# A change to a kernel

A Trainium2 kernel in raw Bass. Each change is traced through the code before it is run; then its result is given, and at the end why.

## The inputs

From the reference program:

~~~python
D_MODEL = 1024
BATCH = 1
SEQ = 256
DEPTH = 1
N_META = 16
ATTN_HEADS = 4
ATTN_HEAD_DIM = 64
ATTN_VALUE_DIM = 2 * ATTN_HEAD_DIM
ATTN_WIDTH = ATTN_HEADS * ATTN_VALUE_DIM
CONV_WIDTH = D_MODEL - ATTN_WIDTH
CONV_K = 3
MIX_WIDTH = ATTN_WIDTH + CONV_WIDTH
IN_PROJ_WIDTH = 3 * ATTN_WIDTH + 3 * CONV_WIDTH
N_EXPERTS = 16
EC_CAPACITY_FACTOR = 2
D_FF_EXPERT = 2 * D_MODEL
ROPE_THETA = 10000.0
Q_BLOCK = 128
NORM_EPS = 1e-6
N_BRANCHES = 4
BRANCH_WIDTH = 512
D_FF = 4 * D_MODEL
DN_HEADS = 4
DN_HEAD_DIM = 128
DN_CONV = 4
DN_CHUNK = 64
MLA_HEADS = 4
MLA_Q_RANK = 256
MLA_KV_RANK = 128
MLA_NOPE = 128
MLA_ROPE = 64
MLA_V = 128
MLA_QK_DIM = MLA_NOPE + MLA_ROPE
SG_GROUPS = 4
SG_GROUP_DIM = 128
SG_CHUNK = 128
FOX_HEADS = 4
FOX_HEAD_DIM = 128
D_IN = sum(IN_SPLITS)
_drawn_inputs = setup_inputs
def setup_inputs(seed=0):
    out = dict(first_inputs(seed))
    for name, value in second_inputs(seed + 1).items():
        if name != "x":
            out[name + "_2"] = value
    return out
def setup_inputs(seed=0):
    import zlib
    import numpy as np
    out = dict(_drawn_inputs(seed))
    spreads = {}
    factors = {'lambda_q1': 8.0,
     'attn_subln_g': 3.729,
     'ffn_norm_g': 3.964,
     'mla_q_norm_g_2': 6.351,
     'mla_kv_norm_g_2': 3.432,
     'mla_qk_q_g_2': 6.075,
     'mla_qk_k_g_2': 6.016,
     'fox_q_norm_g_2': 4.181,
     'fox_k_norm_g_2': 4.613,
     'dn_out_norm_g_2': 3.466,
     'sg_v_norm_g_2': 4.938,
     'sg_b_s_2': 3.411}
    for name, (base, spread) in spreads.items():
        noise = np.random.default_rng([zlib.crc32(name.encode()), seed]).standard_normal(out[name].shape)
        drawn = base * np.exp(spread * noise) if base else spread * noise
        out[name] = __import__('jax').numpy.asarray(drawn.astype(out[name].dtype))
    for name, factor in factors.items():
        out[name] = (out[name] * factor).astype(out[name].dtype)
    return out
~~~

## The kernel

This version passes the check below. Parts that the changes do not touch are left out, as marked.

~~~python
from contextlib import ExitStack
from itertools import cycle
import numpy as np
import concourse.bass as bass
from concourse import mybir
F32 = mybir.dt.float32
F32R = mybir.dt.float32r
I32 = mybir.dt.int32
ALU = mybir.AluOpType
ACT = mybir.ActivationFunctionType
AX = mybir.AxisListType.X
P = 128
D = 1024
L = 272
NM = 16
NE = 16
CAP = 34
EPS = 1e-6
# ... lines 19 to 24 stand in the diff
W_N1, W_CONV, W_DT, W_ALOG, W_OUTG, W_QN, W_KVN, W_QG, W_KG = 0, 8, 56, 60, 64, 65, 67, 68, 260
W_SGB, W_FQ, W_FK, W_FB, W_QGC, W_KGC, W_SGG = 452, 456, 457, 458, 462, 463, 470
NW2 = 982
TWO_PI = 6.283185307179586
C1 = 6.28125
C2 = float(np.float32(0.0019350051879882812))
C3 = TWO_PI - C1 - C2
V_MIXG, V_CONV, V_SUB, V_LAM, V_WR = 0, 8, 20, 21, 277
# ... lines 33 to 48 left out
def constants():
    c = np.zeros((P, NCST), np.float32)
    c[:, C_ID:C_ID + 128] = np.eye(P)
    c[:, C_ONE:C_ONE + 128] = 1.0
    for m in range(P):
        if m % 64 < 32:
            c[m + 32, C_ROT + m] = -1.0
        else:
            c[m - 32, C_ROT + m] = 1.0
    inv = (np.float32(10000.0) ** (-np.arange(0, 64, 2, dtype=np.float32) / np.float32(64))).astype(np.float32)
# ... lines 59 to 65 stand in the diff
    j, i = np.arange(P)[:, None], np.arange(P)[None, :]
    k[:, K_TRIC:K_TRIC + 128] = (j <= i) & (j // 64 == i // 64)
    k[:, K_TRI:K_TRI + 128] = j <= i
    k[:, K_ONE:K_ONE + 128] = 1.0
    k[:, K_BLK:K_BLK + 128] = j // 64 == i // 64
    k[:64, K_SEL:K_SEL + 128] = 1.0
    k[64:, K_SEL + 128:K_SEL + 256] = 1.0
    for n in range(6):
        s = 1 << n
        k[:, K_LEV + 128 * n:K_LEV + 128 * n + 128] = (i // s % 2 == 1) & (j // s == i // s - 1)
    k[:, K_MB + 128:K_MB + 256] = np.where(i <= j, 0.0, -1e30)
    k[:, K_INV:K_INV + 32] = (np.float32(10000.0) ** (-np.arange(0, 64, 2, dtype=np.float32) / np.float32(64)))[None, :]
# ... lines 78 to 88 left out
    def mark(self, name, *event, by=1):
        self.count[name] = self.count.get(name, 0) + by
        if not self.final:
            assert event not in self.value, event
        self.value[event] = (name, self.count[name])
        return self.sem(name), by
    def at(self, *event):
        if not self.final:
            return None, 0
        name, n = self.value[event]
        return self.sem(name), n
    def now(self, name):
        return self.sem(name), self.count.get(name, 0)
# ... lines 102 to 104 left out
    def wait_ge(self, sem, value):
        if sem is not None and self.reached.get(sem.name, 0) < value:
            self.e.wait_ge(sem, value)
            self.reached[sem.name] = value
class Rehearsal:
    def then_inc(self, sem, by):
        return self
# ... lines 112 to 116 left out
    def wait_ge(self, sem, value):
        return self
# ... lines 119 to 124 left out
        before, self.held[bank] = self.held.get(bank), tile
        self.where[tile] = bank
        return before
    def of(self, *tile):
        return self.where.get(tile, 0)
def bc(ap, axis, n):
    a = ap.unsqueeze(axis)
    shape = list(a.shape)
    shape[axis] = n
    return a.broadcast_to(shape)
# ... lines 135 to 138 left out
        def sb(name, col, cols, dt=F32):
            return nc.alloc_sbuf_tensor_at("sb_" + name, [P, cols], dt, offset=base + 4 * col)[:, :]
        self.cst = cst = sb("cst", 0, NCST)
        self.vec = vec = sb("vec", 992, 416)
        self.gbc = sb("gbc", 1408, 1024)
        hx = 2432
        self.H = sb("H", hx, 3072).rearrange("p (t d) -> p t d", t=3)
# ... lines 146 to 151 left out
        self.ident = cst[:, C_ID:C_ID + 128]
# ... lines 153 to 157 left out
        self.wr = vec[:, V_WR:V_WR + 128].rearrange("p (k c) -> p k c", k=8)
# ... lines 159 to 165 left out
        self.ss, self.rs, self.mhalf = small(4), small(4), small(16)
# ... lines 167 to 171 left out
        self.rt, self.m8 = small(12), small(8)
# ... lines 173 to 185 left out
        at = [ring0]
# ... lines 187 to 194 left out
        at[0] = ring0 + 2048 * (WH_SLOT + 2)
# ... lines 196 to 207 left out
        at[0] = mix0
        self.qraw, self.t1, self.t2 = take("qraw", 2 * L, 2), take("t1", 2 * L, 2), take("t2", 2 * L, 2)
        at[0] = ar0
        self.XN = take("XN", 3072, 3)
# ... lines 212 to 222 left out
        at[0] = ar0
        self.XG = take("XG", 8 * 576, 8)
        self.S = sb("S", at[0], 2 * NE * CAP, F32R).rearrange("p (a b c) -> p a b c", a=2, b=NE)
        at[0] += 2 * NE * CAP
        self.GA, self.GT = take("GA", 256, 2), take("GT", 256, 2)
        at[0] = ar0 + 6272
# ... lines 229 to 232 left out
        self.lg, self.af, self.ps = take("lg", 48, 3), take("af", 48, 3), take("ps", 48, 3)
        assert at[0] <= nc_top
        hi = sb("XNhi", xn0, 2048, F32R).rearrange("p (t c) -> p t c", t=2)
        lo = [sb("XNlo0", xn0 + 2048, 1024, F32R), sb("XNlo1", hx + 2048, 1024, F32R)]
        self.XNp = [[hi[:, ti, :] for ti in range(2)], lo]
        at[0] = ring0
# ... lines 239 to 248 left out
        self.raw = [sb(f"raw{r}", raw0 + 1024 * r, 1024) for r in range(RAW)]
        at[0] = raw0 + 1024 * RAW
        KW = take("KW", NK2 + NW2)
        self.KW, self.KT, self.VW = KW, KW[:, 0:NK2], KW[:, NK2:NK2 + NW2]
        at[0] = ring0 + 2048 * WP_SLOT
# ... lines 254 to 312 left out
        at[0] = big0
# ... lines 314 to 320 left out
        at[0] = big0 + 16384 + 4 * 256
# ... lines 322 to 328 left out
        w, hi, lo = (v.rearrange("p (k c) -> p k c", k=8) for v in (self.ring[i], self.wh[j % 5], self.ring_lo[i]))
# ... lines 330 to 333 left out
        at = (0, 2048, 2048, 0)[i] + m * 256
# ... lines 335 to 349 left out
def pe_program(pe, m, sig, banks):
    e, at, mark = pe.e, sig.at, sig.mark
    PS, ident = m.PS, m.ident
    def room(bank, *tile):
        before = banks.put(bank, *tile)
# ... lines 355 to 358 left out
    for ti, (c0, n) in enumerate(TT):
        for half in range(2):
# ... lines 361 to 365 left out
            ins.then_inc(*mark("pe_turn", "in", "hnT1", ti, half))
# ... lines 367 to 370 left out
    def proj(tile, bank, j):
        b = room(bank, *tile)
        hi = m.first_piece(j)[1]
# ... lines 374 to 376 left out
        hi, lo = first(j)
        for k in range(8):
            e.matmul(PS[:, b, 0:L], lo[:, k, :], m.hnp[0][:, k, :], start=False, stop=False)
        for ti in range(3):
            for half in range(2):
                pe.wait_ge(*at("hn lo", ti, half))
# ... lines 383 to 390 left out
    for ti in range(3):
        for half in range(2):
            pe.wait_ge(*at("hn hi", ti, half))
# ... lines 394 to 397 left out
    for ti, (c0, n) in enumerate(TT):
# ... lines 399 to 413 left out
    def scores(u):
        ti, h = divmod(u, 4)
        c0, n = TT[ti]
        for i in range(2):
# ... lines 418 to 421 left out
            rows = slice(64 * i, 64 * i + 64)
            e.matmul(PS[0:n, b, 0:L], m.qT[rows, h, c0:c0 + n], m.kT[rows, h, :], start=True, stop=True).then_inc(*mark("pe_attn", "in", "s", u, i))
    def turn_probs(u):
        ti, h = divmod(u, 4)
# ... lines 426 to 431 left out
    def values(u):
        ti, h = divmod(u, 4)
# ... lines 434 to 438 left out
        for kt, (k0, kn) in enumerate(TT):
# ... lines 440 to 442 left out
    def turn_out(ti):
        c0, n = TT[ti]
        b = room(5 if ti < 2 else 4, "oT", ti)
        pe.wait_ge(*at("o normed", ti))
        for h in range(4):
            ins = e.transpose(PS[:, b, h * 128:h * 128 + n], m.O[0:n, ti, h * 128:h * 128 + 128], ident[0:n, 0:n])
# ... lines 449 to 462 left out
    def out_tile(ti, db, bank):
        c0, n = TT[ti]
        b = room(bank, "wo", ti, db)
        for m4 in range(4):
            pe.wait_ge(*at("out", "conv", 3 * m4 + 2))
        pe.wait_ge(*at("out", "oT", ti))
        for c in range(8):
            pe.wait_ge(*at("w", 12 + c // 2))
            w = m.ring[ring_slot(12 + c // 2)]
# ... lines 472 to 485 stand in the diff
    turn_out(2)
    c0, n = TT[2]
    b = room(5, "wo2")
    pe.wait_ge(*at("out", "oT", 2))
    for c in range(4):
        for g in range(4):
            ch, db = 4 * (g % 2) + c, g // 2
            w = m.ring[ring_slot(12 + ch // 2)]
            o = (ch % 2) * 1024 + db * 512
# ... lines 495 to 515 stand in the diff
        pe.wait_ge(*at("aff", ti))
        ins = e.transpose(PS[0:16, b, c0:c0 + n], m.af[0:n, ti, :], ident[0:n, 0:n])
    ins.then_inc(*mark("pe_out", "in", "affT"))
    b = room(7, "ranksT")
    pe.wait_ge(*at("ranks"))
    for ti, (c0, n) in enumerate(TT[:2]):
        ins = e.transpose(PS[0:n, b, ti * 16:ti * 16 + 16], m.aT[0:16, c0:c0 + n], ident[0:16, 0:16])
    ins.then_inc(*mark("pe_out", "in", "ranksT"))
    misc = cycle((5, 6, 7))
    def gather(c):
        for half in range(2):
            b = room((4, 6)[c % 2] + half, "xg", c, half)
            for ti in range(2):
                pe.wait_ge(*at("xn hi", ti))
                pe.wait_ge(*at("xn lo", ti))
                pe.wait_ge(*at("slots", half, ti))
                for q in range(2):
                    ins = e.matmul(PS[:, b, 0:272], m.XNp[q][ti][:, c * 128:c * 128 + 128], m.S[:, ti, 8 * half:8 * half + 8, :],
                                   start=(ti == 0 and q == 0), stop=(ti == 1 and q == 1))
            ins.then_inc(*mark("pe_moe", "in", "xg", c, half))
# ... lines 536 to 556 left out
        for ti in range(2):
# ... lines 558 to 560 left out
    def scatter(p):
# ... lines 562 to 564 left out
        for db in range(2):
            for ti in range(2):
                b = room(next(misc), "sc", p, ti, db)
                e.matmul(PS[:, b, :], m.GT[:, ti, :], m.Y[:, db * 512:db * 512 + 512], start=True, stop=True).then_inc(*mark("pe_moe", "in", "sc", p, ti, db))
# ... lines 569 to 626 left out
        hi, lo = (x.rearrange("p (k c) -> p k c", k=8) for x in piece(n))
# ... lines 628 to 676 left out
    for ti in range(2):
# ... lines 678 to 699 left out
    for ti in range(2):
# ... lines 701 to 705 left out
        for ti in range(2):
# ... lines 707 to 797 left out
    for ti in range(2):
        pe.wait_ge(*at("kg", ti))
    eight(lambda r: m.KG[:, r // 4, r % 4, :], lambda r: m.XT[:, r, :], "W", 0)
    for c in range(4):
        ti, r0 = c // 2, 64 * (c % 2)
        rows = slice(r0, r0 + 64)
# ... lines 804 to 834 left out
        for ti in range(2):
# ... lines 836 to 845 left out
        for ti in range(2):
# ... lines 847 to 865 left out
        fox, h, ti = UNITS[u]
# ... lines 867 to 882 left out
        ti = UNITS[u][2]
# ... lines 884 to 889 left out
        fox, h, ti = UNITS[u]
# ... lines 891 to 933 left out
        for db in range(2):
# ... lines 935 to 963 left out
def act_program(act, m, sig, banks, t):
    e, at, mark, now = act.e, sig.at, sig.mark, sig.now
    PS, H = m.PS, m.H
# ... lines 967 to 973 left out
    for ti, (c0, n) in enumerate(TT):
        act.wait_ge(*at("x", ti))
        act.wait_ge(*now("act_norm"))
        e.activation(m.junk[0:n, :], H[0:n, ti, :], ACT.Square, accum_out=m.ss[0:n, ti:ti + 1]).then_inc(*mark("act_norm", "ss1", ti))
    def first_hi(j):
        w, hi, lo = m.first_piece(j)
# ... lines 980 to 985 left out
    def rows_hi(ti):
        c0, n = TT[ti]
        for half in range(2):
            k4 = slice(4 * half, 4 * half + 4)
            act.wait_ge(*at("out", "hnT1", ti, half))
            e.copy(m.hnp[0][:, k4, c0:c0 + n], m.hnT[:, k4, c0:c0 + n]).then_inc(*mark("act_norm", "hn hi", ti, half))
# ... lines 992 to 997 left out
    for n in range(8):
# ... lines 999 to 1005 left out
        if n == 3:
# ... lines 1007 to 1011 left out
            e.activation(m.l3, m.l2, ACT.Exp).then_inc(*mark("act_norm", "lambda exps"))
    for ti, (c0, n) in enumerate(TT):
# ... lines 1014 to 1020 left out
    def turned_probs(u):
# ... lines 1022 to 1027 left out
        e.copy(m.AT[:, u % 2, 0:2, 0:n], src).then_inc(*mark("act_attn", "AT half", u))
# ... lines 1029 to 1059 left out
    def square(ti):
        n = TT[ti][1]
        act.wait_ge(*at("in", "conv", 11))
        act.wait_ge(*now("act_out"))
        e.activation(m.junk[0:n, :], H[0:n, ti, :], ACT.Square, accum_out=m.ss[0:n, ti:ti + 1]).then_inc(*mark("act_out", "ss2", ti))
    def normed_hi(ti):
        act.wait_ge(*at("xn2", ti))
        act.wait_ge(*at("in", "o", 2))
        e.copy(m.XNp[0][ti], m.XN[:, ti, :]).then_inc(*mark("act_out", "xn hi", ti))
    def normed_turned(ti):
        c0, n = TT[ti]
        b = banks.of("hnT2", ti, 0)
        act.wait_ge(*at("in", "hnT2", ti, 0))
        src = PS[:, b, :].rearrange("p (k c) -> p k c", k=4)[:, :, 0:n]
        e.copy(m.hnT[:, 0:4, c0:c0 + n], src).then_inc(*mark("act_out", "out", "hnT2", ti, 0))
    act.wait_ge(*at("out", "wo", 0, 0))
    act.wait_ge(*at("out", "wo", 0, 1))
    act.wait_ge(*at("cos"))
    square(0)
    normed_hi(0)
    b = banks.of("wo2")
    act.wait_ge(*at("in", "wo2"))
    act.wait_ge(*at("in", "oT", 2))
    for g in range(1, 4):
        e.copy(m.O[0:NM, g - 1, :], PS[32 * g:32 * g + NM, b, :]).then_inc(*mark("act_out", "wo2 quarter", g))
# ... lines 1085 to 1101 stand in the diff
    e.dma_start(m.gbc, t["gbc"][1]).then_inc(*mark("ld_gbc", "gbc", 1, by=16))
    def hi(n):
        if n < P_END:
            act.wait_ge(*at("raw", raw_turn(n)))
            if n >= WR:
                act.wait_ge(*at(*piece_done(n - WR)))
            e.copy(m.wp_hi[n % WR], m.raw[raw_turn(n) % RAW]).then_inc(*mark("act_split", "hi", n))
    for c in range(8):
# ... lines 1110 to 1140 left out
    for ti in range(2):
        for db in range(2):
            act.wait_ge(*at("out", "sc", 7, ti, db))
        row_sums(H[:, ti, :], m.fr[:, ti:ti + 1], "h", ti)
    e.dma_start(m.SW, t["sgw"]).then_inc(*mark("ld_sgw", "sgw", by=16))
    for ti in range(2):
# ... lines 1147 to 1172 left out
        for ti in range(2):
# ... lines 1174 to 1191 left out
    e.activation(m.spa, m.spa, ACT.Exp, scale=-1.0).then_inc(*mark("act_gdn", "sp exp"))
    act.wait_ge(*at("out", "nat", 0, 1))
    e.activation(m.beta, m.MS[:, :, 452:456], ACT.Exp, scale=-1.0).then_inc(*mark("act_gdn", "beta exp"))
    act.wait_ge(*at("kw2"))
    e.activation(m.ea, m.VW[:, W_ALOG:W_ALOG + 4], ACT.Exp).then_inc(*mark("act_gdn", "ea"))
    act.wait_ge(*at("sp one"))
    e.activation(m.spa, m.spa, ACT.Ln).then_inc(*mark("act_gdn", "sp ln"))
    for ti in range(2):
        act.wait_ge(*at("in", "N", ti, 0))
        e.copy(m.N[:, ti, 0:4, :], PS[:, banks.of("N", ti, 0), :].rearrange("p (g c) -> p g c", g=4)).then_inc(*mark("act_gdn", "out", "N", ti, 0))
    for ti in range(2):
# ... lines 1203 to 1208 left out
    e.activation(m.eg, m.GC[:, 0:8], ACT.Exp).then_inc(*mark("act_gdn", "eg"))
    act.wait_ge(*at("ed"))
    e.activation(m.ed, m.ed, ACT.Exp).then_inc(*mark("act_gdn", "ed exp"))
# ... lines 1212 to 1218 left out
    for ti in range(2):
# ... lines 1220 to 1227 left out
    for ti in range(2):
# ... lines 1229 to 1232 left out
    for ti in range(2):
# ... lines 1234 to 1241 left out
    for ti in range(2):
# ... lines 1243 to 1318 left out
    for c in range(4):
        rows = slice(64 * (c % 2), 64 * (c % 2) + 64)
# ... lines 1321 to 1328 left out
        for ti in range(2):
# ... lines 1330 to 1336 left out
        for ti in range(2):
# ... lines 1338 to 1351 left out
        e.activation(S_, S_, ACT.Exp, bias=m.sr[:, o:o + 1], scale=1.0, accum_out=m.sr[:, o + 1:o + 2]).then_inc(*mark("act_attn2", "score exp", u))
# ... lines 1353 to 1359 left out
        fox, h, ti = UNITS[u]
# ... lines 1361 to 1421 left out
    for k in range(8):
        act.wait_ge(*at("in", "h2", k // 2))
        act.wait_ge(*at("in", "h2o", 1, 1))
        e.mul(m.hT[0][:, k, :], PS[:, banks.of("h2", k // 2), 256 * (k % 2):256 * (k % 2) + 256],
              m.vec[:, V_N2 + k:V_N2 + k + 1]).then_inc(*mark("act_norm2", "h2 hi", k))
# ... lines 1427 to 1443 left out
    for db in range(2):
        for ti in range(2):
            act.wait_ge(*at("out", "ff2", ti, db))
            e.dma_start(t["out"][:, ti, db * 512:db * 512 + 512], H[:, ti, db * 512:db * 512 + 512]).then_inc(*mark("st_out", "stored", ti, db, by=16))
# ... lines 1448 to 1466 left out
def dve_program(dve, m, sig, banks, t):
    e, at, mark, now = dve.e, sig.at, sig.mark, sig.now
    PS, H = m.PS, m.H
    mhalf, kk, rr, ang = m.mhalf, m.kk, m.rr, m.ang
    e.memset(mhalf, -0.5).then_inc(*mark("dve_norm", "mhalf"))
    for ti, (c0, n) in enumerate(TT):
        rs = m.rs[0:n, ti:ti + 1]
        dve.wait_ge(*at("ss1", ti))
        e.tensor_scalar(rs, m.ss[0:n, ti:ti + 1], 1.0 / D, EPS, ALU.mult, ALU.add).then_inc(*mark("dve_norm", "ms1", ti))
        dve.wait_ge(*at("rs1", ti))
        e.tensor_scalar(m.XN[0:n, ti, :], H[0:n, ti, :], rs, None, ALU.mult).then_inc(*mark("dve_norm", "xn1", ti))
    dve.wait_ge(*at("vec"))
    for ti, (c0, n) in enumerate(TT):
        for half in range(2):
            dve.wait_ge(*at("in", "hnT1", ti, half))
            src = PS[:, banks.of("hnT1", ti, half), :].rearrange("p (k c) -> p k c", k=4)[:, :, 0:n]
            g = bc(m.vec[:, V_MIXG + half * 4:V_MIXG + half * 4 + 4], 2, n)
            e.tensor_tensor(m.hnT[:, half * 4:half * 4 + 4, c0:c0 + n], src, g, ALU.mult).then_inc(*mark("dve_norm", "out", "hnT1", ti, half))
    def first_lo(j):
        w, hi, lo = m.first_piece(j)
        dve.wait_ge(*at("first hi", j))
        e.tensor_tensor(lo, w, hi.bitcast(F32), ALU.subtract).then_inc(*mark("dve_first", "first lo", j))
    first_lo(0)
    for ti, (c0, n) in enumerate(TT):
        for half in range(2):
            hn, hi, lo = (v[:, half * 4:half * 4 + 4, c0:c0 + n] for v in (m.hnT, *m.hnp))
            dve.wait_ge(*at("hn hi", ti, half))
            e.tensor_tensor(lo, hn, hi.bitcast(F32), ALU.subtract).then_inc(*mark("dve_norm", "hn lo", ti, half))
# ... lines 1495 to 1498 left out
    e.tensor_copy(m.posf, m.posi).then_inc(*mark("dve_norm", "posf"))
    dve.wait_ge(*now("dve_norm"))
    e.tensor_tensor(ang.rearrange("p (t c) -> p t c", t=2), bc(m.posf, 2, 32), bc(m.invf, 1, 2), ALU.mult).then_inc(*mark("dve_norm", "ang"))
    dve.wait_ge(*now("dve_norm"))
    e.tensor_scalar(kk, ang, 1.0 / TWO_PI, 12582912.0, ALU.mult, ALU.add).then_inc(*mark("dve_norm", "turns raw"))
    dve.wait_ge(*now("dve_norm"))
    e.tensor_scalar(kk, kk, -12582912.0, None, ALU.add).then_inc(*mark("dve_norm", "turns"))
    for i, (c, src) in enumerate(((C1, ang), (C2, rr), (C3, rr))):
        dve.wait_ge(*now("dve_norm"))
        e.scalar_tensor_tensor(rr, kk, -c, src, ALU.mult, ALU.add).then_inc(*mark("dve_norm", "less turns", i))
    dve.wait_ge(*now("dve_norm"))
    e.tensor_scalar(rr, rr, 3.1415925, -3.1415925, ALU.min, ALU.max).then_inc(*mark("dve_norm", "angle"))
    dve.wait_ge(*now("dve_norm"))
    e.tensor_scalar(kk, rr, TWO_PI / 4, TWO_PI / 2, ALU.add, ALU.is_gt).then_inc(*mark("dve_norm", "over"))
    dve.wait_ge(*now("dve_norm"))
    e.scalar_tensor_tensor(kk, kk, -TWO_PI, rr, ALU.mult, ALU.add).then_inc(*mark("dve_norm", "wrapped"))
    dve.wait_ge(*now("dve_norm"))
# ... lines 1516 to 1521 stand in the diff
    e.tensor_tensor(lt, vl[:, :, 0, :], vl[:, :, 1, :], ALU.mult).then_inc(*mark("dve_norm", "lambda products"))
    dve.wait_ge(*now("dve_norm"))
    e.tensor_reduce(m.l2, lt, AX, ALU.add).then_inc(*mark("dve_norm", "lambda sums"))
    def rotated(n):
        which, h = divmod(n, 4)
        j = n % 2
        dve.wait_ge(*at("in", "rot", n))
        dve.wait_ge(*at("rotm"))
# ... lines 1530 to 1543 left out
    e.tensor_tensor(m.lam[:, 0:1], m.l3[:, 1:2], m.l3[:, 0:1], ALU.subtract).then_inc(*mark("dve_rope", "lambda raw"))
# ... lines 1545 to 1553 left out
    def softmax(u):
        ti, h = divmod(u, 4)
        n = TT[ti][1]
        j = u % 2
        rowm, rowl, rows, rowr = (m.st[0:n, 8 * j + 2 * q:8 * j + 2 * q + 2] for q in range(4))
        for i in range(2):
            dve.wait_ge(*at("in", "s", u, i))
            e.tensor_reduce(rowm[:, i:i + 1], PS[0:n, banks.of("s", u, i), 0:L], AX, ALU.max, negate=True).then_inc(*mark("dve_attn", "rowmax", u, i))
# ... lines 1562 to 1565 left out
        e.reciprocal(rowr, rows).then_inc(*mark("dve_attn", "row inverse", u))
# ... lines 1567 to 1571 left out
        e.tensor_scalar(m.Am[0:n, j, :], m.Pm[0:n, j, 1, :], rowl[:, 1:2], None, ALU.mult).then_inc(*mark("dve_attn", "A half", u))
# ... lines 1573 to 1599 left out
    def out_sums(ti):
        n = TT[ti][1]
        ss, sr = m.oss[0:n, 4 * ti:4 * ti + 4], m.osr[0:n, 4 * ti:4 * ti + 4]
        dve.wait_ge(*at("o squares", ti))
        e.tensor_reduce(ss, m.Osq[0:n, :].rearrange("p (h d) -> p h d", h=4), AX, ALU.add).then_inc(*mark("dve_attn", "o sums", ti))
        dve.wait_ge(*now("dve_attn"))
        e.tensor_scalar(sr, ss, 1.0 / 128, EPS, ALU.mult, ALU.add).then_inc(*mark("dve_attn", "o means", ti))
    def out_normed(ti):
        n = TT[ti][1]
# ... lines 1609 to 1611 left out
        e.tensor_tensor(o3, o3, bc(sr, 2, 128), ALU.mult).then_inc(*mark("dve_attn", "o normed", ti))
    def out_turned(ti):
        c0, n = TT[ti]
        dve.wait_ge(*at("in", "oT", ti))
        e.tensor_scalar(m.mixT[:, 0:4, c0:c0 + n], PS[:, banks.of("oT", ti), :].rearrange("p (h c) -> p h c", h=4)[:, :, 0:n],
                        m.vec[:, V_SUB:V_SUB + 1], 0.8, ALU.mult, ALU.mult).then_inc(*mark("dve_attn", "out", "oT", ti))
    for u in range(12):
        softmax(u)
        conv(u)
        if u == 0:
            values_sum()
        if u in (5, 9):
            out_sums(u // 4 - 1)
        if u in (6, 10):
            out_normed(u // 4 - 1)
        if u in (7, 11):
# ... lines 1628 to 1638 stand in the diff
    def normed_lo(ti):
        dve.wait_ge(*at("xn hi", ti))
        e.tensor_tensor(m.XNp[1][ti], m.XN[:, ti, :], m.XNp[0][ti].bitcast(F32), ALU.subtract).then_inc(*mark("dve_out", "xn lo", ti))
    def normed_turned(ti):
        c0, n = TT[ti]
# ... lines 1644 to 1656 stand in the diff
    dve.wait_ge(*at("in", "wo2"))
    h0, h1 = H[0:NM, 2, 0:512], H[0:NM, 2, 512:1024]
    dve.wait_ge(*at("wo2 quarter", 3))
    e.tensor_tensor(h0, h0, PS[0:NM, b, :], ALU.add).then_inc(*mark("dve_out", "out", "wo2"))
    e.tensor_tensor(h1, h1, m.O[0:NM, 1, :], ALU.add).then_inc(*mark("dve_out", "meta part"))
    dve.wait_ge(*now("dve_out"))
# ... lines 1663 to 1679 stand in the diff
        e.tensor_scalar(m.af[0:n, ti, :], m.lg[0:n, ti, :], rinv, None, ALU.mult).then_inc(*mark("dve_out", "aff", ti))
    aT, wk = m.aT, m.wk
    dve.wait_ge(*at("in", "affT"))
    e.tensor_copy(aT[0:16, 0:L], PS[0:16, banks.of("affT"), 0:L]).then_inc(*mark("dve_route", "out", "affT"))
    e.memset(aT[0:16, L:L + 6], 2.0).then_inc(*mark("dve_route", "pad"))
    cur = aT
    for r in range(5):
        nxt = wk[:, r % 2, :]
        dve.wait_ge(*now("dve_route"))
        e.max(m.m8[0:16, :], cur[0:16, :]).then_inc(*mark("dve_route", "max8", r))
        dve.wait_ge(*now("dve_route"))
        e.match_replace(nxt[0:16, :], m.m8[0:16, :], cur[0:16, :], -1.0).then_inc(*mark("dve_route", "taken", r))
        cur = nxt
    mk, cs, fin = wk[0:16, 1, 0:L], aT[0:16, 0:L], wk[0:16, 0, 0:L]
    dve.wait_ge(*now("dve_route"))
    e.tensor_scalar(mk, fin, -1.0, None, ALU.is_equal).then_inc(*mark("dve_route", "mask"))
# ... lines 1696 to 1704 stand in the diff
    dve.wait_ge(*now("dve_route"))
    for half in range(2):
# ... lines 1707 to 1712 stand in the diff
        if n < P_END:
            dve.wait_ge(*at("hi", n))
            e.tensor_tensor(m.wp_lo[n % WR], m.raw[raw_turn(n) % RAW], m.wp_hi[n % WR].bitcast(F32), ALU.subtract).then_inc(*mark("dve_split", "lo", n))
    def scattered(p):
        for db in range(2):
            for ti in range(2):
                hv = H[:, ti, db * 512:db * 512 + 512]
                dve.wait_ge(*at("in", "sc", p, ti, db))
                e.tensor_tensor(hv, hv, PS[:, banks.of("sc", p, ti, db), :], ALU.add).then_inc(*mark("dve_moe", "out", "sc", p, ti, db))
# ... lines 1722 to 1724 left out
    dve.wait_ge(*now("dve_route"))
    for ex in range(NE):
# ... lines 1727 to 1731 left out
        if ex % 2 == 0:
            if ex >= 2:
                scattered(p - 1)
            for ti in range(2):
                if p > 0:
                    dve.wait_ge(*at("in", "gt", p - 1))
                e.tensor_tensor(m.GA[:, ti, :].rearrange("p (e s) -> p e s", e=2)[:, :, 0:CAP], m.S[:, ti, 2 * p:2 * p + 2, :].bitcast(F32),
                                bc(m.af[:, ti, 2 * p:2 * p + 2], 2, CAP), ALU.mult).then_inc(*mark("dve_moe", "gated", p, ti))
# ... lines 1740 to 1751 left out
    for k in range(8):
        src, g = turned(k)
        dve.wait_ge(*at("early hi", k - k % 2 + 1))
        e.scalar_tensor_tensor(m.hTu[1][:, k, :], src, g, m.hTu[0][:, k, :].bitcast(F32), ALU.mult, ALU.subtract).then_inc(*mark("dve_norm2", "early lo", k))
    dve.wait_ge(*now("dve_moe"))
    dve.wait_ge(*at("gbc", 1))
    for ti in range(2):
        e.tensor_tensor(m.XB[:, ti, :], H[:, ti, :], m.gbc, ALU.mult).then_inc(*mark("dve_norm2", "hg", ti))
    for ti in range(2):
        x = m.fr[:, ti:ti + 1]
        dve.wait_ge(*at("sums", "h", ti))
        e.tensor_scalar(x, x, 1.0 / D, EPS, ALU.mult, ALU.add).then_inc(*mark("dve_norm2", "mean h", ti))
    lo(3)
    for ti in range(2):
# ... lines 1766 to 1768 left out
        e.scalar_tensor_tensor(z, y, 1.0 / D, x, ALU.mult, ALU.mult).then_inc(*mark("dve_norm2", "mean hg", ti))
        dve.wait_ge(*now("dve_norm2"))
        e.tensor_scalar(z, z, x, EPS, ALU.mult, ALU.add).then_inc(*mark("dve_norm2", "mean hg eps", ti))
    for ti in range(2):
        x, z = m.fr[:, ti:ti + 1], m.fr[:, 4 + ti:5 + ti]
        dve.wait_ge(*at("power hg", ti))
        e.tensor_scalar(z, z, x, None, ALU.mult).then_inc(*mark("dve_norm2", "h1 scale", ti))
        dve.wait_ge(*now("dve_norm2"))
        e.tensor_scalar(m.ZD[:, 128 * ti:128 * ti + 128], m.ident, z, None, ALU.mult).then_inc(*mark("dve_norm2", "diagonal", ti))
# ... lines 1778 to 1786 left out
    for j in range(4):
        s_ = slice(2 * j, 2 * j + 2)
        dve.wait_ge(*at("h1 hi", j))
        e.tensor_tensor(m.hT[1][:, s_, :], m.tmp[:, s_, :], m.hT[0][:, s_, :].bitcast(F32), ALU.subtract).then_inc(*mark("dve_norm2", "h1 lo", j))
# ... lines 1791 to 1808 left out
    for n in range(18, P_NAT + 9 + 3):
        lo(n)
        if n < 20:
            ti = n - 18
            e.scalar_tensor_tensor(H[:, ti, :], H[:, ti, :], m.fr[:, ti:ti + 1], m.gbc, ALU.mult, ALU.mult).then_inc(*mark("dve_norm2", "residual", ti))
    def nat(s):
        lo(P_NAT + s + 3)
    def mean_of(c, mean, *event):
        dve.wait_ge(*at("sums", *event))
        e.tensor_scalar(c, c, mean, EPS, ALU.mult, ALU.add).then_inc(*mark("dve_side", "mean", *event))
    spx, spa, beta = m.spx, m.spa, m.beta
    for ti in range(2):
        dve.wait_ge(*at("out", "nat", 0, ti))
    e.tensor_tensor(spx[:, :, 0:4], m.MS[:, :, 448:452], bc(m.VW[:, W_DT:W_DT + 4], 1, 2), ALU.add).then_inc(*mark("dve_gdn", "sp dt"))
# ... lines 1823 to 1845 left out
    for ti in range(2):
# ... lines 1847 to 1864 left out
    for ti in range(2):
# ... lines 1866 to 1882 left out
    for ti in range(2):
# ... lines 1884 to 1889 left out
        for ti in range(2):
# ... lines 1891 to 1896 left out
        for name, a, z, mean in parts[:2]:
# ... lines 1898 to 2011 left out
    for c in range(4):
        ti, r0 = c // 2, 64 * (c % 2)
        rows = slice(r0, r0 + 64)
# ... lines 2015 to 2044 left out
        for ti in range(2):
# ... lines 2046 to 2070 left out
    def softmax(u):
        fox, h, ti = UNITS[u]
        nk = 128 * ti + 128
        S_, o = m.SCs[u % 4][:, 0:nk], 3 * (u % 4)
        bias, scale = (m.DM[:, h % 2, ti, 0:nk], 128.0 ** -0.5) if fox else (m.MB[:, 256 - nk:256], m.c4["q", ti][:, h:h + 1])
# ... lines 2076 to 2125 left out
    def branch_lo(i):
# ... lines 2127 to 2129 left out
        e.tensor_tensor(m.BH[:, 1, i % 2, :], m.BTf[:, 1024 * BPOS[i]:1024 * BPOS[i] + 1024], m.BH[:, 0, i % 2, :].bitcast(F32),
                        ALU.subtract).then_inc(*mark("dve_merge", "branch lo", i))
# ... lines 2132 to 2151 left out
    for c in range(8):
        dve.wait_ge(*at("MT hi", c))
        e.scalar_tensor_tensor(m.hT[1][:, c, :], m.MT[:, c, :], 0.5, m.hT[0][:, c, :].bitcast(F32), ALU.mult, ALU.subtract).then_inc(*mark("dve_merge", "MT lo", c))
    for c in range(8):
        lo(P_OUT + c + 3)
    for db in range(2):
        for ti in range(2):
            hv = H[:, ti, db * 512:db * 512 + 512]
            dve.wait_ge(*at("in", "h2o", ti, db))
            dve.wait_ge(*at("residual", ti))
            e.tensor_tensor(hv, hv, PS[:, banks.of("h2o", ti, db), :], ALU.add).then_inc(*mark("dve_merge", "out", "h2o", ti, db))
    for k in range(8):
# ... lines 2164 to 2166 left out
        e.scalar_tensor_tensor(m.hT[1][:, k, :], PS[:, banks.of("h2", j), 256 * (k % 2):256 * (k % 2) + 256], m.vec[:, V_N2 + k:V_N2 + k + 1],
                               m.hT[0][:, k, :].bitcast(F32), ALU.mult, ALU.subtract).then_inc(*mark("dve_norm2", *event))
    def hidden_lo(i):
        s_ = m.RL[:, i % 8, 1, :]
        dve.wait_ge(*at("ff hi", i))
        e.tensor_tensor(m.fh[1][:, i, :], s_, m.fh[0][:, i, :].bitcast(F32), ALU.subtract).then_inc(*mark("dve_ff", "ff lo", i))
    for i in range(32):
# ... lines 2174 to 2181 left out
        if i in (8, 10):
            r = m.fr[:, 4 + i // 2:5 + i // 2]
            dve.wait_ge(*at("sums", "h2", i // 2 - 4))
            e.tensor_scalar(r, r, 1.0 / D, EPS, ALU.mult, ALU.add).then_inc(*mark("dve_norm2", "mean h2", i // 2 - 4))
            dve.wait_ge(*now("dve_norm2"))
            e.reciprocal(r, r).then_inc(*mark("dve_norm2", "h2 scale", i // 2 - 4))
# ... lines 2188 to 2190 left out
    for db in range(2):
        for ti in range(2):
            hv = H[:, ti, db * 512:db * 512 + 512]
            dve.wait_ge(*at("in", "ff2", ti, db))
            dve.wait_ge(*at("h2 scale", ti))
            e.scalar_tensor_tensor(hv, PS[:, banks.of("ff2", ti, db), :], m.fr[:, 8 + ti:9 + ti], hv, ALU.mult, ALU.add).then_inc(*mark("dve_ff", "out", "ff2", ti, db))
def pool_program(pool, m, sig, banks, t):
    e, at, mark, now = pool.e, sig.at, sig.mark, sig.now
    mhalf, KT, VW = m.mhalf, m.KT, m.VW
    pool.wait_ge(*at("mhalf"))
    for ti, (c0, n) in enumerate(TT):
        rs = m.rs[0:n, ti:ti + 1]
        pool.wait_ge(*at("ms1", ti))
        pool.wait_ge(*now("pool_first"))
        e.tensor_tensor(rs, rs, mhalf[0:n, 0:1], ALU.pow).then_inc(*mark("pool_first", "rs1", ti))
    for n in range(8):
# ... lines 2207 to 2210 left out
        pool.wait_ge(*now("pool_first"))
        e.tensor_tensor(m.t1[:, n % 2, :], m.qraw[:, n % 2, :], m.cosT, ALU.mult).then_inc(*mark("pool_first", "q cos", n))
    e.memset(m.up[:, :, 0:1], 0.0).then_inc(*mark("pool_first", "up left"))
    e.memset(m.up[:, :, L + 1:L + 2], 0.0).then_inc(*mark("pool_first", "up zero"))
    for ti, (c0, n) in enumerate(TT):
# ... lines 2216 to 2218 left out
        pool.wait_ge(*now("pool_first"))
        e.tensor_tensor(m.Osq[0:n, :], m.O[0:n, ti, :], m.O[0:n, ti, :], ALU.mult).then_inc(*mark("pool_first", "o squares", ti))
        sr = m.osr[0:n, 4 * ti:4 * ti + 4]
        pool.wait_ge(*at("o means", ti))
        pool.wait_ge(*now("pool_first"))
        e.tensor_tensor(sr, sr, mhalf[0:n, 0:4], ALU.pow).then_inc(*mark("pool_first", "o power", ti))
    for ti in (0, 2, 1):
        c0, n = TT[ti]
        rs = m.rs[0:n, ti:ti + 1]
# ... lines 2228 to 2233 stand in the diff
        e.tensor_tensor(m.wp_lo[n], m.raw[n], m.wp_hi[n].bitcast(F32), ALU.subtract).then_inc(*mark("pool_norm", "lo", n))
    pool.wait_ge(*at("in", "sc", 7, 1, 1))
    e.memset(m.cb[:, :, 0:3], 0.0).then_inc(*mark("pool_norm", "cb zero"))
    for name, o in (("h", 0), ("hg", 4)):
        for ti in range(2):
            x = m.fr[:, o + ti:o + ti + 1]
            pool.wait_ge(*at("mean " + name if o == 0 else "mean hg eps", ti))
            pool.wait_ge(*now("pool_norm"))
            e.tensor_tensor(x, x, mhalf[:, 0:1], ALU.pow).then_inc(*mark("pool_norm", "power " + name, ti))
    pool.wait_ge(*now("pool_norm"))
    def power(c, G, *event):
        pool.wait_ge(*at("mean", *event))
# ... lines 2246 to 2249 left out
    for name, table, o in (("q", m.rope_q, W_QG + 128), ("k", m.rope_k, W_KG + 128)):
        g1, g2 = (bc(VW[:, o + 32 * i:o + 32 * i + 32], 1, 2) for i in range(2))
        for i, (a, g) in enumerate(((m.cosN, g1), (m.sinN, g2), (m.cosN, g2), (m.sinN, g1))):
            e.tensor_tensor(table[:, i], a, g, ALU.mult).then_inc(*mark("pool_side", "table", name, i))
    for ti in range(2):
        power(m.n8[ti], 8, "n8", ti)
    def turned(out, x, table, w, *event):
# ... lines 2257 to 2261 left out
        e.tensor_tensor(out[..., 0:32], w[0], w[1], ALU.subtract).then_inc(*mark("pool_side", "turned first", *event))
        e.tensor_tensor(out[..., 32:64], w[2], w[3], ALU.add).then_inc(*mark("pool_side", *event))
    for ti in range(2):
        pool.wait_ge(*at("out", "nat", 0, ti))
        turned(m.KR[:, ti, :], m.MS[:, ti, 384:448], [m.rope_k[:, i, ti, :] for i in range(4)], [m.kr_w[:, i, :] for i in range(4)], "k rotated", ti)
    def level_mask(n):
        pool.wait_ge(*now("pool_side"))
        mask = KT[:, K_LEV + 128 * n:K_LEV + 128 * n + 128]
        e.tensor_tensor(m.M[n % 2], m.LT, bc(mask, 1, 8), ALU.mult).then_inc(*mark("pool_side", "level", n))
    for ti in range(2):
# ... lines 2272 to 2296 left out
    for ti in range(2):
# ... lines 2298 to 2303 left out
    for ti in range(2):
# ... lines 2305 to 2314 left out
def sp_program(sp, m, sig, banks, t):
    e, at, mark = sp.e, sig.at, sig.mark
# ... lines 2317 to 2345 left out
    def fetch(i, src):
# ... lines 2347 to 2350 left out
        elif i == 1:
            sp.wait_ge(*at("ident"))
            sp.wait_ge(*at("vec"))
# ... lines 2354 to 2377 left out
    def fetch_raw(r, src, freed):
# ... lines 2379 to 2382 left out
        e.dma_start(m.raw[r % RAW][:, 0:src.shape[1]], src).then_inc(*mark(f"raw{r % RAW}", "raw", r, by=16))
# ... lines 2384 to 2399 left out
        m.PS = ctx.enter_context(nc.psum_tensor("PS", [P, 8, 512], F32))
        sig = Signals(lambda name: ctx.enter_context(nc.semaphore(name)))
        banks = Banks()
# ... lines 2403 to 2425 left out
def pack_T(w):
    K, N = w.shape
    return np.ascontiguousarray(w.reshape(K // 128, 128, N // 256, 256).transpose(2, 1, 0, 3)).reshape(N // 256, 128, -1)
def pack_N(w):
    K, N = w.shape
    a = w.reshape(K // 512, 4, 128, N // 512, 512).transpose(3, 0, 2, 1, 4)
    return np.ascontiguousarray(a).reshape(-1, 128, 2048)
def tiles(w):
    return np.ascontiguousarray(w.reshape(8, 128, -1, 128).transpose(2, 1, 0, 3)).reshape(-1, 128, 1024)
def blocks(w):
    return np.ascontiguousarray(w.reshape(4, 2, 128, -1, 512).transpose(3, 0, 2, 1, 4)).reshape(-1, 128, 1024)
def pack_R(w):
    K, N = w.shape
    return np.ascontiguousarray(w.reshape(K // 256, 2, 128, N).transpose(0, 2, 1, 3)).reshape(-1, 128, 2 * N)
def col(v):
    return np.ascontiguousarray(v.reshape(-1, 128).T)
def layout(i):
    a = {}
    a["x"] = np.ascontiguousarray(i["x"][0].reshape(2, 128, D).transpose(1, 0, 2))
    a["meta"] = np.ascontiguousarray(i["meta_tokens"])
# ... lines 2446 to 2451 stand in the diff
    a["w_in"] = np.concatenate([pack_T(order[0]), pack_T(order[1]), pack_N(w[:, 1024:1536]), pack_T(np.concatenate(tri, 1))])
    a["w_out"] = pack_R(i["w_out"][0])
    g = np.stack([i[n][0].reshape(NE, 4, 2, 128, 2048) for n in ("w_gate", "w_up")], 3)
    a["w_gate_up"] = np.ascontiguousarray(g.transpose(0, 1, 4, 2, 3, 5)).reshape(NE, 4, 128, 8192)
    a["w_down"] = np.ascontiguousarray(i["w_down"][0].reshape(NE, 2, 8, 128, D).transpose(0, 1, 3, 2, 4)).reshape(NE, 2, 128, 8 * D)
    v = np.zeros((P, NVEC), np.float32)
    v[:, V_MIXG:V_MIXG + 8] = col(i["mix_norm_g"][0])
    cw = i["conv_w"][0]
# ... lines 2460 to 2466 left out
    v[:, V_N2:V_N2 + 8] = col(i["norm2_g_2"][0])
    a["vec"] = v
    g = np.zeros((2, P, D), np.float32)
    g[0] = i["ffn_norm_g"][0][None, :]
    g[1] = i["final_norm_g"][None, :]
    a["gbc"] = g
    a["pos"] = np.ascontiguousarray(i["positions_2"][0].reshape(2, 128).T)
    w = i["w_in_2"][0]
    q_, z_, a_, b_, cq, ckv, kr, su, sv, fq, ff, gt = np.split(
        w, np.cumsum([1536, 512, 4, 4, 256, 128, 64, 512, 512, 1536, 4])[:11], axis=1)
    misc = np.concatenate([cq, ckv, kr, a_, b_, ff, np.zeros((D, 52), np.float32)], 1)
    rows = lambda w: w.reshape(-1, 128, 1024)
    a["w2"] = np.concatenate([
        tiles(q_), blocks(np.concatenate([misc, z_, su, sv, fq], 1)), tiles(gt),
        *(x.reshape(4, 128, 4, 2, 128).transpose(2, 1, 3, 0, 4).reshape(4, 128, 1024) for x in i["w_branch_2"][0]),
        rows(i["w_out_2"][0]), tiles(i["w_ff1_2"][0]), rows(i["w_ff2_2"][0])])
    a["w2_uq"] = np.ascontiguousarray(i["mla_w_uq_2"][0].reshape(2, 128, 768))
    a["w2_ukv"] = np.ascontiguousarray(i["mla_w_ukv_2"][0])
    a["sgw"] = np.ascontiguousarray(i["sg_w_s_2"][0].transpose(2, 0, 1))
# ... lines 2486 to 2516 left out
~~~

## The check

Each version is built for the chip and then run in the instruction-level simulator with its race detector on. The run must end, and the outputs must be finite and agree with the reference within bounds. A version can fail by a data race, a semaphore race, a deadlock, NaN or inf, wrong values, a read of memory that it has not written, or a refusal by the build. The simulator fills memory that was never written with NaN and refuses most reads of bytes that still belong to an earlier tile. The race detector takes semaphore waits and drains, with what follows from them, as order. Queue order serves between TensorE's matmuls and transposes, except in the row-tile case below; on another engine it does not order a compute instruction's write after an earlier compute instruction's read, whatever the distance. It also counts as data races, when nothing orders them, two engines on one PSUM bank and 32-partition quadrant, reads included; two matmuls from different row tiles of one tiling mode into one bank and quadrant; and two Pool instructions in which different Q7 cores both read or both write the same 16 partitions, the cores being counted from each operand's start partition. A wait on an engine's compute instruction covers its earlier compute instructions. Most reads of SBUF or PSUM bytes last written under another tensor's name are refused, padding included.

## Change 1, to the kernel above

~~~diff
--- before.py
+++ after.py
@@ -19,6 +19,7 @@
 TT = [(16, 128), (144, 128), (0, 16)]
 C_ID, C_ONE, C_ROT, C_COS, C_SIN, C_IOTA = 0, 128, 256, 384, 656, 928
 C_GF, C_N1 = 964, 972
+C_FG = 980
 NCST = 992
 K_TRIC, K_TRI, K_ONE, K_BLK, K_SEL, K_LEV, K_MB, K_INV = 0, 128, 256, 384, 512, 768, 1536, 1792
 NK2 = 1824
@@ -59,7 +60,7 @@
     ang = np.arange(L, dtype=np.float32)[:, None] * inv[None, :]
     c[:, C_COS:C_COS + L] = np.tile(np.cos(ang).T, (4, 1))
     c[:, C_SIN:C_SIN + L] = np.tile(np.sin(ang).T, (4, 1))
-    c[:, C_IOTA:C_IOTA + 64] = np.arange(64)[None, :]
+    c[:, C_IOTA:C_IOTA + 36] = np.arange(1, 37)[None, :]
     return c
 def constants_2():
     k = np.zeros((P, NK2), np.float32)
@@ -472,14 +473,14 @@
             o = (c % 2) * 1024 + db * 512
             ins = e.matmul(PS[0:n, b, :], m.mixT[:, c, c0:c0 + n], w[:, o:o + 512], start=(c == 0), stop=(c == 7))
         ins.then_inc(*mark("pe_out", "in", "wo", ti, db))
-    def turn_normed(ti, b0, b1):
+    def turn_rows(ti, b0, b1):
         c0, n = TT[ti]
         for half in range(2):
             b = room((b0, b1)[half], "hnT2", ti, half)
-            pe.wait_ge(*at("xn2", ti))
+            pe.wait_ge(*(at("out", "wo", ti, half) if ti < 2 else at("meta rows")))
             for k in range(4):
                 c = half * 4 + k
-                ins = e.transpose(PS[:, b, k * 128:k * 128 + n], m.XN[0:n, ti, c * 128:c * 128 + 128], ident[0:n, 0:n])
+                ins = e.transpose(PS[:, b, k * 128:k * 128 + n], m.H[0:n, ti, c * 128:c * 128 + 128], ident[0:n, 0:n])
             ins.then_inc(*mark("pe_out", "in", "hnT2", ti, half))
     out_tile(0, 0, 0)
     out_tile(0, 1, 1)
@@ -495,21 +496,21 @@
             ins = e.matmul(PS[32 * g:32 * g + n, b, :], m.mixT[:, ch, c0:c0 + n], w[:, o:o + 512], start=(c == 0), stop=(c == 3),
                            tile_position=(0, 32 * g))
     ins.then_inc(*mark("pe_out", "in", "wo2"))
-    turn_normed(0, 6, 7)
+    turn_rows(0, 6, 7)
     out_tile(1, 0, 2)
+    turn_rows(2, 0, 1)
     out_tile(1, 1, 3)
-    turn_normed(2, 0, 1)
+    turn_rows(1, 2, 3)
     def logits(ti, bank):
         c0, n = TT[ti]
         b = room(bank, "lg", ti)
-        pe.wait_ge(*at("out", "hnT2", ti, 0))
-        pe.wait_ge(*at("out", "hnT2", ti, 1))
+        pe.wait_ge(*at("router gains"))
         for k in range(8):
+            pe.wait_ge(*at("out", "hnT2", ti, k // 4))
             ins = e.matmul(PS[0:n, b, 0:16], m.hnT[:, k, c0:c0 + n], m.wr[:, k, :], start=(k == 0), stop=(k == 7))
         ins.then_inc(*mark("pe_out", "in", "lg", ti))
     logits(0, 4)
     logits(2, 5)
-    turn_normed(1, 2, 3)
     logits(1, 6)
     b = room(7, "affT")
     for ti, (c0, n) in enumerate(TT):
@@ -1085,17 +1086,18 @@
     normed_turned(0)
     act.wait_ge(*at("meta rows"))
     square(2)
+    normed_turned(2)
     act.wait_ge(*at("out", "wo", 1, 0))
     act.wait_ge(*at("out", "wo", 1, 1))
     square(1)
-    normed_turned(2)
-    normed_hi(1)
     normed_turned(1)
     for ti in (0, 2, 1):
         c0, n = TT[ti]
         b = banks.of("lg", ti)
+        if ti == 1:
+            normed_hi(1)
         act.wait_ge(*at("logit max", ti))
-        e.activation(m.lg[0:n, ti, :], PS[0:n, b, 0:16], ACT.Exp, bias=m.rt[0:n, 4 * ti:4 * ti + 1], scale=1.0,
+        e.activation(m.lg[0:n, ti, :], PS[0:n, b, 0:16], ACT.Exp, bias=m.rt[0:n, 4 * ti:4 * ti + 1], scale=m.rs[0:n, ti:ti + 1],
                      accum_out=m.rt[0:n, 4 * ti + 1:4 * ti + 2]).then_inc(*mark("act_out", "out", "lg", ti))
     act.wait_ge(*at("ranks"))
     act.wait_ge(*at("in", "ranksT"))
@@ -1516,6 +1518,8 @@
     e.tensor_scalar(kk, kk, TWO_PI / 4, 3.1415925, ALU.add, ALU.min).then_inc(*mark("dve_norm", "quarter on"))
     dve.wait_ge(*now("dve_norm"))
     e.tensor_scalar(kk, kk, -3.1415925, None, ALU.max).then_inc(*mark("dve_norm", "angle cos"))
+    dve.wait_ge(*at("vec"))
+    e.tensor_tensor(m.wr, m.wr, bc(m.cst[:, C_FG:C_FG + 8], 2, 16), ALU.mult).then_inc(*mark("dve_norm", "router gains"))
     e.tensor_tensor(m.g1, m.cst[:, C_GF:C_GF + 8], m.cst[:, C_N1:C_N1 + 8], ALU.mult).then_inc(*mark("dve_norm", "gains"))
     vl = m.vec[:, V_LAM:V_LAM + 256].rearrange("p (i a d) -> p i a d", i=2, a=2)
     lt = m.lt.rearrange("p (i d) -> p i d", i=2)
@@ -1628,11 +1632,13 @@
             out_turned(u // 4 - 1)
     out_sums(2)
     out_normed(2)
+    def mean(ti):
+        n = TT[ti][1]
+        dve.wait_ge(*at("ss2", ti))
+        e.tensor_scalar(m.rs[0:n, ti:ti + 1], m.ss[0:n, ti:ti + 1], 1.0 / D, EPS, ALU.mult, ALU.add).then_inc(*mark("dve_out", "ms2", ti))
     def normed(ti):
         n = TT[ti][1]
         rs = m.rs[0:n, ti:ti + 1]
-        dve.wait_ge(*at("ss2", ti))
-        e.tensor_scalar(rs, m.ss[0:n, ti:ti + 1], 1.0 / D, EPS, ALU.mult, ALU.add).then_inc(*mark("dve_out", "ms2", ti))
         dve.wait_ge(*at("rs2", ti))
         dve.wait_ge(*at("gbc", 0))
         e.scalar_tensor_tensor(m.XN[0:n, ti, :], H[0:n, ti, :], rs, m.gbc[0:n, :], ALU.mult, ALU.mult).then_inc(*mark("dve_out", "xn2", ti))
@@ -1644,13 +1650,14 @@
         dve.wait_ge(*at("in", "hnT2", ti, 1))
         src = PS[:, banks.of("hnT2", ti, 1), :].rearrange("p (k c) -> p k c", k=4)[:, :, 0:n]
         e.tensor_copy(m.hnT[:, 4:8, c0:c0 + n], src).then_inc(*mark("dve_out", "out", "hnT2", ti, 1))
-    def residual(ti):
-        for db in range(2):
-            hv = H[:, ti, db * 512:db * 512 + 512]
-            dve.wait_ge(*at("in", "wo", ti, db))
-            e.tensor_tensor(hv, hv, PS[:, banks.of("wo", ti, db), :], ALU.add).then_inc(*mark("dve_out", "out", "wo", ti, db))
-    residual(0)
+    def residual(ti, db):
+        hv = H[:, ti, db * 512:db * 512 + 512]
+        dve.wait_ge(*at("in", "wo", ti, db))
+        e.tensor_tensor(hv, hv, PS[:, banks.of("wo", ti, db), :], ALU.add).then_inc(*mark("dve_out", "out", "wo", ti, db))
+    residual(0, 0)
+    residual(0, 1)
     out_turned(2)
+    mean(0)
     normed(0)
     normed_lo(0)
     b = banks.of("wo2")
@@ -1663,17 +1670,24 @@
     e.tensor_tensor(h0, h0, m.O[0:NM, 0, :], ALU.add).then_inc(*mark("dve_out", "meta half"))
     e.tensor_tensor(h1, h1, m.O[0:NM, 2, :], ALU.add).then_inc(*mark("dve_out", "meta rows"))
     normed_turned(0)
-    normed(2)
-    residual(1)
+    mean(2)
+    residual(1, 0)
+    normed_turned(2)
+    residual(1, 1)
+    mean(1)
+    normed_turned(1)
     normed(1)
-    normed_turned(2)
-    normed_turned(1)
-    normed_lo(1)
     for ti in (0, 2, 1):
-        c0, n = TT[ti]
-        rmax, rsum, rinv = (m.rt[0:n, 4 * ti + q:4 * ti + q + 1] for q in range(3))
+        n = TT[ti][1]
+        rmax = m.rt[0:n, 4 * ti:4 * ti + 1]
         dve.wait_ge(*at("in", "lg", ti))
-        e.tensor_reduce(rmax, PS[0:n, banks.of("lg", ti), 0:16], AX, ALU.max, negate=True).then_inc(*mark("dve_out", "logit max", ti))
+        e.tensor_reduce(rmax, PS[0:n, banks.of("lg", ti), 0:16], AX, ALU.max, negate=True).then_inc(*mark("dve_out", "logit max raw", ti))
+        dve.wait_ge(*at("rs2", ti))
+        dve.wait_ge(*now("dve_out"))
+        e.tensor_scalar(rmax, rmax, m.rs[0:n, ti:ti + 1], None, ALU.mult).then_inc(*mark("dve_out", "logit max", ti))
+    for ti in (0, 2, 1):
+        n = TT[ti][1]
+        rsum, rinv = (m.rt[0:n, 4 * ti + q:4 * ti + q + 1] for q in (1, 2))
         dve.wait_ge(*at("out", "lg", ti))
         e.reciprocal(rinv, rsum).then_inc(*mark("dve_out", "aff inverse", ti))
         dve.wait_ge(*now("dve_out"))
@@ -1696,9 +1710,7 @@
     dve.wait_ge(*now("dve_route"))
     e.tensor_tensor_scan(cs, m.ones[0:16, 0:1].broadcast_to([16, L]), mk, 0.0, ALU.mult, ALU.add).then_inc(*mark("dve_route", "count"))
     dve.wait_ge(*now("dve_route"))
-    e.tensor_tensor(cs, cs, mk, ALU.mult).then_inc(*mark("dve_route", "masked"))
-    dve.wait_ge(*now("dve_route"))
-    e.tensor_scalar(cs, cs, -1.0, None, ALU.add).then_inc(*mark("dve_route", "ranks"))
+    e.tensor_tensor(cs, cs, mk, ALU.mult).then_inc(*mark("dve_route", "ranks"))
     b = banks.of("ranksT")
     dve.wait_ge(*at("in", "ranksT"))
     e.tensor_copy(m.ps[:, 0:2, :], PS[:, b, 0:32].rearrange("p (t c) -> p t c", t=2)).then_inc(*mark("dve_route", "out", "ranksT"))
@@ -1707,6 +1719,7 @@
         e0, e1 = 8 * half, 8 * half + 8
         for ti in range(2):
             e.tensor_tensor(m.S[:, ti, e0:e1, :], bc(m.iota[:, 0:CAP], 1, 8), bc(m.ps[:, ti, e0:e1], 2, CAP), ALU.is_equal).then_inc(*mark("dve_route", "slots", half, ti))
+    dve.wait_ge(*at("xn lo", 1))
     e.memset(m.XG[:, :, NE * CAP:576], 0.0).then_inc(*mark("dve_route", "xg pad"))
     e.memset(m.GA, 0.0).then_inc(*mark("dve_route", "ga zero"))
     def lo(n):
@@ -2228,6 +2241,8 @@
         pool.wait_ge(*at("ms2", ti))
         pool.wait_ge(*now("pool_first"))
         e.tensor_tensor(rs, rs, mhalf[0:n, 0:1], ALU.pow).then_inc(*mark("pool_first", "rs2", ti))
+    pool.wait_ge(*at("xn hi", 1))
+    e.tensor_tensor(m.XNp[1][1], m.XN[:, 1, :], m.XNp[0][1].bitcast(F32), ALU.subtract).then_inc(*mark("pool_first", "xn lo", 1))
     pool.wait_ge(*now("pool_first"))
     for n in range(3):
         pool.wait_ge(*at("hi", n))
@@ -2446,6 +2461,7 @@
     a["cst"] = constants()
     a["cst"][:, C_GF:C_GF + 8] = col(i["final_norm_g"])
     a["cst"][:, C_N1:C_N1 + 8] = col(i["norm1_g_2"][0])
+    a["cst"][:, C_FG:C_FG + 8] = col(i["ffn_norm_g"][0])
     w = i["w_in"][0]
     order = [w[:, 512:1024], w[:, 0:512]]
     tri = [w[:, o + 128 * m:o + 128 * m + 128] for m in range(4) for o in (1536, 2560, 2048)]
~~~

### Trace

1. Hunks in order.
 - `C_FG = 980`; iota becomes 36 columns of 1..36.
 - PE `turn_rows` transposes `m.H` instead of `m.XN`, with new waits.
 - PE order: `turn_rows(2, 0, 1)` moves before `out_tile(1, 1, 3)`, `turn_rows(1, 2, 3)` before the logits; the logits wait on `router gains` and per half.
 - ACT: `normed_turned(2)` moves up, `normed_hi(1)` moves down, and Exp takes `scale=m.rs`.
 - DVE: `m.wr` is scaled in place by `C_FG`; `mean` splits off; `residual` is per half; `normed(2)` and `normed_lo(1)` go; the maximum is scaled by `rs`; the rank loses its -1; `xg pad` gets a wait.
 - Pool writes `XNp[1][1]`.
 - Host fills `C_FG`.

2. Constant columns. Iota covers 928..963, `C_GF` 964..971, `C_N1` 972..979, `C_FG` 980..987, below `NCST = 992`. The old 64-wide iota ran under the gains and was overwritten by the host; 36 columns suffice for `m.iota[:, 0:CAP]` with CAP = 34.

3. Ranks. The scan counts 1..34 at chosen tokens; `cs * mk` gives 0 elsewhere. `is_equal` against 1..34 picks slot s for count s+1, and 0 matches nothing. The old pair was count-1 against 0..33 with -1 unmatched. Same S. The `ranks` event moves to the multiply, the last writer of `aT`, and PE's `at("ranks")` follows it.

4. Router arithmetic. Before: logit = sum(H·rs·g·w). Now `hnT` holds raw H turned, `m.wr` holds w·g, and Exp applies `scale=rs`. `C_FG` is `col(i["ffn_norm_g"][0])`, element 128k+p at [p,k], matching `m.wr[:, k, :]`. The bias is `negate=True` maximum of the raw logits, times rs, which is positive, so it is -max of the scaled ones. The ScalarE page of the Trainium skill gives `func(scale * in + bias)` and allows per-partition pointer operands; both are [n, 1] from partition 0. The result agrees up to fp32 rounding.

5. Is `m.wr` loaded and ordered? The DVE waits on `vec`, whose region holds columns 277..404. It reads `C_FG` next to `C_GF` and `C_N1`, which the following instruction already reads; the exact DMA covering them is in lines left out. `bc` gives [128, 8, 16], equal to `m.wr`. It is in place with identical patterns, on fp32 SBUF. The only printed reader, `logits`, now waits on `router gains`, so PE cannot read the unscaled weights.

6. Does `turn_rows` read finished rows? For ti 0 and 1, half h reads H columns 512h..512h+511, exactly what `residual(ti, h)` writes before `out wo ti h`. For ti = 2 it waits on `meta rows`, the last DVE write; h0's final add, `meta half`, is earlier on the same engine and so is covered.

7. PSUM banks, assuming `room` waits on the previous tile's "out" event (its body is partly left out). turn_rows(2): banks 0, 1 held `wo 0 0` and `wo 0 1`, released by the residuals. turn_rows(1): 2, 3 held `wo 1 0`, `wo 1 1`, and the explicit waits say the same. logits: bank 4 after `oT 2`, 5 after `wo2` (DVE waited for quarter 3, so ACT's reads are over), 6 after `hnT2 0 0`. During turn_rows(1) half 0 PE writes bank 2 while DVE may read bank 3: separate banks. ACT and DVE copies take halves in different banks. Each lg bank is read by DVE first, then by ACT after `logit max`.

8. Deadlock? PE: wo(0,0), wo(0,1), oT2, wo2, rows 0, wo(1,0), rows 2, wo(1,1), rows 1, logits 0, 2, 1. DVE: residuals of 0, out_turned(2), mean 0 (needs ss2 0), normed 0 (Pool rs2 0), lo 0 (ACT hi 0), meta rows (quarters, needing wo2 and oT2), turned 0, mean 2, residual(1,0), turned 2, residual(1,1), mean 1, turned 1, normed 1. ACT: square 0, hi 0, quarters, turned 0, square 2 (meta rows), turned 2, square 1 (both residuals of 1), turned 1. DVE's `mean(2)` needs ACT's square 2, which needs turned 0 and meta rows, both available. `residual(1,1)` needs wo(1,1), behind rows 2, which needs meta rows. `mean(1)` needs square 1, which needs turned 2 on ACT, fed by rows 2. Every edge points backwards; no cycle.

9. Exp phase. DVE's first loop waits `lg 0, 2, 1` and `rs2`; ACT runs Exp 0, Exp 2, then `normed_hi(1)`, which needs `xn2 1`, issued on DVE before that loop. DVE's second loop waits for the Exps only after all three maxima are issued. The in-place `rmax` scaling waits `now("dve_out")`, so the reduce has landed. ACT's read of `rs` follows `logit max`, itself behind `rs2`.

10. Pool's new subtract. `XNlo1` lies at hx+2048, the bytes of H tile 2. Who still reads those? ACT `square(2)` precedes `xn hi 1` on ACT, so Pool's wait covers it. PE `turn_rows(2)` half 1 is not waited for by ACT's `normed_turned(2)`, which waits only on half 0. Is that a race? ACT's `normed_turned(1)` waits `in hnT2 1 0`, a later PE instruction, before `xn hi 1`. The wait covers both halves of rows 2. DVE's meta writes precede PE's read. This closes.

11. The other side of that subtract: Pool reads `XN[:, 1, :]`, written by DVE before ACT's hi copy. XN shares ar0 with XG; XG's pad columns begin at 544, inside XN. The new `dve.wait_ge(*at("xn lo", 1))` precedes `xg pad`. S begins 4608 columns up, above XN's 3072, so the slots need no such wait. Gathered copies into XG follow PE's gather, which waits `xn lo` for both tiles. Pool touches SBUF only, and the fp32r output form matches its `wp_lo` subtract.

12. Can Pool's wait starve anything? It stands after `rs2` for 0, 2, 1, which DVE and ACT need, and before `lo` 0..2. ACT reaches `normed_hi(1)` without those. DVE's wait at `xg pad` needs only Pool's subtract. No cycle.

13. Removed pieces. `xn2 2` loses its only printed waiter, the old `turn_normed`. The reload of `gbc` follows `ranks`, later on DVE than `xn2 1`. The later local `mean` in `parts` does not rebind the function `mean(ti)`; `mean_of` has its own parameter.

14. Weighing: no fault found. The riskiest access is Pool's write of `XNlo1` over H tile 2; ACT's wait on `in hnT2 1 0` ahead of `xn hi 1` closes it. What remains is the hidden load of `C_FG` and the hidden frees. Forecast: the version passes.

Verdict before the run: it passes the check (chance of passing: 88 in 100).

### Result

The version passed the check. It also gave the right result on a Trainium2 chip.

## Why change 1 passed

A near version failed with a data race:

~~~text
RaceCondition: Single-core race (core 0)
WRITE(sb_XG_99) without proper synchronization with prior op READ(sb_XN_76) which is Pool instruction #28, but this WRITE is only synchronized with Pool instructions through #27.
Prior Instruction I-4502 :  PL TensorTensor wait:S[act_out]>=13 out=[dt.float32r@sb_XNlo1_111_set:[[1024, 128], [1, 1024]]] in=[dt.float32@sb_XN_76_set+1024:[[3072, 128], [1, 1024]], dt.float32@sb_XNhi_109_set+1024:[[2048, 128], [1, 1024]]] op=AluOpType.subtract  update:S[pool_first]++1
Current Instruction I-2916 : DVE Memset out=[dt.float32@sb_XG_99_set+544:[[4608, 128], [576, 8], [1, 32]]] mode=Const constant=0  update:S[dve_route]++1
~~~

From that version to this one:

~~~diff
--- before.py
+++ after.py
@@ -1720,4 +1720,5 @@
         for ti in range(2):
             e.tensor_tensor(m.S[:, ti, e0:e1, :], bc(m.iota[:, 0:CAP], 1, 8), bc(m.ps[:, ti, e0:e1], 2, CAP), ALU.is_equal).then_inc(*mark("dve_route", "slots", half, ti))
+    dve.wait_ge(*at("xn lo", 1))
     e.memset(m.XG[:, :, NE * CAP:576], 0.0).then_inc(*mark("dve_route", "xg pad"))
     e.memset(m.GA, 0.0).then_inc(*mark("dve_route", "ga zero"))
~~~

The easiest break is the move of the tile 1 subtract from the DVE (`normed_lo(1)`) to Pool. It reads `m.XN[:, 1, :]`, columns 1024 to 2047 of XN. XG starts at the same `ar0`; its pad runs are 32 columns at 544 + 576k, so those at 1120 and 1696 fall inside that read. The DVE memset therefore needs an order after a Pool read. `dve.wait_ge(*at("xn lo", 1))`, just ahead of `xg pad`, gives it.

The near version lacks only that line. Its message names the pair: Pool subtract I-4502 reading `sb_XN_76_set+1024`, and DVE memset I-2916 writing `sb_XG_99_set+544`. The DVE was synchronized through Pool #27, likely the `rs2` power for tile 1, and the read is #28.

Before the change the subtract ran on the DVE ahead of `dve.wait_ge(*now("dve_out"))` in the affinity loop, which covered it.

The deciding rule comes from the check and the message: a write over bytes that another engine reads needs a semaphore path from that read. The Trainium skill's overview likewise says that engines run independently and synchronize only through semaphores. Pool's write of `XNlo1` over H tile 2 is also ordered, through `in hnT2 1 0` and `xn hi 1`.

The trace in hindsight. The forecast was right. Step 11 decided it: it found XG's pad inside XN and named the wait on `xn lo` 1, the line whose absence fails the near version. Step 14 ranked the write of `XNlo1` over H tile 2 as riskiest; that path is closed as step 10 says, while the near run failed at step 11's place. Steps 5, 7 and 14 rested on left-out lines for the load of `C_FG` and the body of `room`; the simulator pass settles both for the checker, and the chip run gave the right result.

To carry over. When a read moves to another engine, list the later writes to buffers that share its bytes, and check that each writer is ordered after the moved instruction, by a wait on it or on a later compute instruction of that engine, directly or through another engine, or by an explicit drain of that engine with what follows from it, since a wait on that engine's previous instruction leaves the read uncovered.
